# A change to a kernel

A Trainium2 kernel in raw Bass. Each change is traced through the code before it is run; then its result is given, and at the end why.

## The inputs

From the reference program:

~~~python
D_MODEL = 1024
BATCH = 1
SEQ = 256
DEPTH = 2
N_MIXERS = 2
N_A = (DEPTH + N_MIXERS - 1) // N_MIXERS
N_B = DEPTH // N_MIXERS
RWKV_HEAD = 64
RWKV_HEADS = D_MODEL // RWKV_HEAD
D_DECAY_LORA = max(32, int(round(1.8 * D_MODEL ** 0.5 / 32)) * 32)
D_AAA_LORA = max(32, int(round(1.8 * D_MODEL ** 0.5 / 32)) * 32)
D_MV_LORA = max(32, int(round(1.3 * D_MODEL ** 0.5 / 32)) * 32)
D_GATE_LORA = max(32, int(round(0.6 * D_MODEL ** 0.8 / 32)) * 32)
GN_EPS = RWKV_HEAD * 1e-5
ATT_HEADS = 16
ATT_HEAD_DIM = D_MODEL // ATT_HEADS
KV_LATENT = 128
IDX_HEADS = 8
IDX_DIM = 64
TOPK_MAX = 256
TOPK_DIV = 4
Q_BLOCK = 128
DSA_PROJ = ATT_HEADS * ATT_HEAD_DIM + KV_LATENT + IDX_HEADS * IDX_DIM + IDX_DIM + IDX_HEADS
REL_BUCKETS = 32
REL_MAX_DIST = 128
FFN_HIDDEN = -(-8 * D_MODEL // (3 * 256)) * 256
DEEPNORM_ALPHA = (2 * DEPTH) ** 0.25
DEEPNORM_BETA = (8 * DEPTH) ** -0.25
LN_EPS = 1e-5
DEPTH_2 = 4
N_MIXERS_2 = 3
N_FOX_LAYERS = (DEPTH_2 + 2) // 3
def setup_inputs(seed=0):
    out = dict(first_inputs(seed))
    for name, value in second_inputs(seed + 1).items():
        if name != "x":
            out[name + "_2"] = value
    return out
def setup_inputs(seed=0):
    import zlib
    import numpy as np
    out = dict(_drawn_inputs(seed))
    spreads = {}
    factors = {'rwkv_w1': 5.678,
     'rwkv_w2': 6.048,
     'rwkv_a1': 2.706,
     'rwkv_a2': 2.688,
     'rwkv_k_k': 5.525,
     'rwkv_k_a': 3.451,
     'rwkv_lnx_g': 4.338,
     'rwkv_lnx_b': 4.184,
     'dsa_kv_norm': 6.44,
     'fox_q_gain_2': 8.0,
     'fox_k_gain_2': 8.0,
     'gla_o_gain_2': 4.555,
     'gdn_o_gain_2': 5.702}
    for name, (base, spread) in spreads.items():
        noise = np.random.default_rng([zlib.crc32(name.encode()), seed]).standard_normal(out[name].shape)
        drawn = base * np.exp(spread * noise) if base else spread * noise
        out[name] = jnp.asarray(drawn.astype(out[name].dtype))
    for name, factor in factors.items():
        out[name] = (out[name] * factor).astype(out[name].dtype)
    return out
~~~

## The kernel

This version passes the check below. Parts that the changes do not touch are left out, as marked.

~~~python
from contextlib import ExitStack, contextmanager
import numpy as np
import concourse.bass as bass
from concourse import mybir
F32 = mybir.dt.float32
F32R = mybir.dt.float32r
U32 = mybir.dt.uint32
ALU = mybir.AluOpType
ACT = mybir.ActivationFunctionType
AX_X = mybir.AxisListType.X
P = 128
T = 256
NT = T // P
D = 1024
KD = D // P
COLS = 512
KG = 4
# ... lines 18 to 53 left out
    where, at = {}, 0
# ... lines 55 to 58 left out
class Core:
    def __init__(self, nc, a, ctx):
        self.nc, self.a, self.ctx = nc, a, ctx
        self.names = 0
        _, self.where = constants()
# ... lines 64 to 66 left out
        self.at = base
        self.x = self.fixed("x_res", [P, NT, D])
        self.con = self.fixed("con", [P, ncon])
        self.cols = self.fixed("cols", [P, 384])
# ... lines 71 to 74 left out
        self.s0 = self.at
# ... lines 76 to 80 left out
        self.s1 = self.hth_at
        self.s2 = top
        self.ps = ctx.enter_context(nc.psum_tensor("ps", [P, 8, COLS], F32))
# ... lines 84 to 87 left out
        self.direct = ctx.enter_context(nc.semaphore("w_raw_used"))
# ... lines 89 to 95 left out
    def fixed(self, name, shape, dt=F32):
# ... lines 97 to 100 left out
    def place(self, name, shape, offset, dt=F32):
        n = int(np.prod(shape[1:])) * 4
        assert offset + n <= 229344, (name, offset, n)
        self.names += 1
        return self.nc.alloc_sbuf_tensor_at(f"{name}_{self.names}", shape, dt, offset=offset)
# ... lines 106 to 112 left out
    def c(self, name, rows=P):
        at, w = self.where[name]
        return self.con[0:rows, at:at + w]
    def plan(self, name, w, blocks, direct=False):
        ktot = w.shape[0] // P
        job = []
        for cols in blocks:
            cols = cols if isinstance(cols, list) else [cols]
# ... lines 121 to 148 left out
    def issue_mod(self, sp, items):
        l, b = items[-1]
        self.issue(sp, self.mod[l, b][-1]["g"] + 1 + NRAW)
# ... lines 152 to 163 left out
        self.nc.vector.tensor_tensor(lo[:, s, 0:c["nk"], 0:c["width"]], self.raw[:, c["slot"], 0:c["nk"], 0:c["width"]],
                                     hi[:, s, 0:c["nk"], 0:c["width"]].bitcast(F32), ALU.subtract).then_inc(self.lo_done, 1)
    def keep_warm(self, n, bank=3, moving=None):
        moving = self.con[:, 0:COLS] if moving is None else moving
        for _ in range(n):
            self.nc.tensor.matmul(self.ps[:, bank, :], self.c("ident"), moving, start=True, stop=True)
# ... lines 170 to 208 left out
    def stage(self, name):
        nc = self.nc
        sems = {}
        def sem(what):
            if what not in sems:
                sems[what] = nc.alloc_semaphore(f"{name}_{what}", num=self.numbers.pop(0))
            return sems[what]
        with nc.Block() as block:
            yield block, sem
        if not self.at_end:
            numbers = [s.num for s in sems.values()]
            nc.clear_and_free_semaphores(list(sems.values()))
            self.numbers += self.cleared
            self.cleared = numbers
class Link:
    def __init__(self, eng, sem):
        self.eng, self.sem, self.n = eng, sem, 0
# ... lines 226 to 230 left out
    return ap.unsqueeze(len(ap.shape)).broadcast_to([*ap.shape, n])
def bc_out(ap, n):
    return ap.unsqueeze(1).broadcast_to([ap.shape[0], n, *ap.shape[1:]])
MU, NORM_W, COND = 0, 48, 80
# ... lines 235 to 245 stand in the diff
        if n >= 1:
            pe.wait_ge(sem("ada_part"), n)
        for c in core.mod[l, b]:
# ... lines 249 to 252 left out
                                          core.raw[:, c["slot"], j, :], start=(k < KG), stop=(k >= KG))
            r.then_inc(core.direct, 1)
    def pe_turn(self, pe, sem, n):
# ... lines 256 to 271 stand in the diff
        dve.wait_ge(sem("ada_turn"), len(self.items))
        n = 0
        while n < len(self.items):
# ... lines 275 to 279 left out
            core.nc.vector.scalar_tensor_tensor(core.modc[:, l, nb * b:nb * b + w], self.turned[:, nb * n:nb * n + w], one(b),
                                                core.cols[:, ADA_B + 48 * l + nb * b:ADA_B + 48 * l + nb * b + w],
                                                ALU.add, ALU.add).then_inc(sem("ada_cols"), 1)
            n = m
class AdaRows:
    def __init__(self, core, gate, columns, share, at):
        self.core, self.columns = core, columns
        self.items = [(gate, 2 * GT2), (gate, 2 * GT2 + 1)] + columns
        self.part = [core.gates[:, i * COLS:i * COLS + COLS] for i in range(2)]
        for _ in columns:
            self.part.append(core.place("ada_sum", [P, COLS], at)[:, :])
# ... lines 291 to 299 left out
        return sum(n for at, n in self.share.items() if at <= upto)
    def issue(self, sp, sem, upto):
        core = self.core
# ... lines 303 to 336 left out
    def turned(self, m):
        return self.core.ps[:, 7, 4 * m:4 * m + 4]
    def turn(self, pe, sem, lo, hi):
        for m in range(lo, hi):
# ... lines 341 to 344 left out
            r.then_inc(sem("ada_turn"), 1)
    def cols(self, dve, sem, lo, hi):
        core = self.core
        dve.wait_ge(sem("ada_turn"), hi)
        for m in range(lo, hi, 2):
            l, b = self.columns[m]
            one = 0.0 if b // 2 in (SH1, SH2) else 1.0
            core.nc.vector.scalar_tensor_tensor(core.modc[:, l, 4 * b:4 * b + 8], core.ps[:, 7, 4 * m:4 * m + 8], one,
                                                core.cols[:, ADA_B + 48 * l + 4 * b:ADA_B + 48 * l + 4 * b + 8],
                                                ALU.add, ALU.add).then_inc(sem("ada_cols"), 1)
def column(core, l, part):
    return core.modc[:, l, KD * part:KD * part + KD]
def stage_begin(core, items, h):
    nc, a, ps = core.nc, core.a, core.ps
    rows = core.place("rows", [P, 3, P], core.s0)
    cs = core.place("csig", [P, KD], core.s0 + 2048)
    crow = core.place("crow", [P, P], core.s0 + 2048 + 64)
    ada = Ada(core, core.s0 + 4096, items, 0, 1)
    scale, bias = column(core, 0, SC1), column(core, 0, SH1)
    rest = [c for l, b in items for c in core.mod[l, b]][-2]["g"]
    with core.stage("begin") as (block, sem):
        @block.sync
        def _(sp):
            def load(i, at, src):
                sp.dma_start(rows[at:at + src.shape[0], i, :], src).then_inc(sem("rows"), 16)
# ... lines 370 to 383 left out
        def _(pe):
            pe.wait_ge(sem("c"), 32)
            nc.tensor.transpose(ps[:, 3, 0:KD], crow[0:KD, :], core.c("ident", KD)[:, 0:KD]).then_inc(sem("c_turned"), 1)
            pe.wait_ge(sem("cond"), 1)
            ada.pe_sums(pe, sem, 0)
            pe.wait_ge(sem("ones"), 16)
            pe.wait_ge(sem("rows"), 16 * 6)
            for i, n in enumerate((80, P, 96)):
                r = nc.tensor.transpose(ps[:, 2, i * P:i * P + n], rows[0:n, i, :], core.c("ident", n)[:, 0:n])
            r.then_inc(sem("rows_turned"), 1)
            for n in range(1, len(items)):
                ada.pe_sums(pe, sem, n)
# ... lines 396 to 401 left out
                        r = nc.tensor.transpose(ps[:, 4 + b, j * T + t * P:j * T + t * P + P], core.x[:, t, k * P:k * P + P], core.c("ident"))
# ... lines 403 to 412 left out
                nc.scalar.copy(core.cols[:, i * P:i * P + n], ps[:, 2, i * P:i * P + n]).then_inc(sem("cols"), 1)
            for n in range(1, len(items)):
                ada.act_part(act, sem, n)
            act.wait_ge(sem("ada_cols"), 2)
# ... lines 417 to 427 left out
            dve.wait_ge(sem("cols"), 3)
            ada.dve_cols(dve, sem)
            dve.wait_ge(sem("ada_cols"), 2)
# ... lines 431 to 436 left out
class Splits:
    def __init__(self, core, names, ahead=None):
        self.core = core
# ... lines 440 to 444 left out
        core.rings = self.hi, self.lo
# ... lines 446 to 448 left out
        self.at = {c["g"]: n for n, c in enumerate(self.chunks)}
# ... lines 450 to 466 left out
class Turned:
    def __init__(self, core, split, src):
        self.core, self.split, self.src = core, split, src
        self.hi, self.lo = core.act_pair()
    def pe(self, pe, sem):
        nc, ps = self.core.nc, self.core.ps
# ... lines 473 to 476 left out
                    r = nc.tensor.transpose(ps[:, 4 + b, j * T + t * P:j * T + t * P + P], self.src[:, t, k * P:k * P + P], self.core.c("ident"))
# ... lines 478 to 497 left out
class Out:
    def __init__(self, core, tag, split, name, src, base=0, gate=None, tmp=None, sums=None):
        self.core, self.tag, self.split, self.src, self.base, self.gate, self.tmp, self.sums = core, tag, split, src, base, gate, tmp, sums
        self.job = core.jobs[name]
        self.e0, self.e1 = split.last(self.job[0]), split.last(self.job[1])
    def s(self, sem, what):
        return sem(f"{self.tag}_{what}")
    def bank(self, n, t):
        return 2 * ((self.base + n) % 2) + t
    def pe(self, pe, sem, between=None):
        core, s, y = self.core, self.split, self.src
# ... lines 509 to 513 left out
        elif self.gate:
            cols = column(core, *self.gate)
# ... lines 516 to 518 left out
                    r = core.nc.tensor.matmul(core.ps[:, 4 + h, j * P:j * P + P], cols[:, k:k + 1].broadcast_to([P, P]), core.c("ident"), start=True, stop=True)
# ... lines 520 to 538 left out
        core, nc = self.core, self.core.nc
# ... lines 540 to 553 left out
class Norm:
    def __init__(self, core, tag, out, name, at):
        self.core, self.tag, self.out, self.job, self.split = core, tag, out, core.jobs[name], out.split
# ... lines 557 to 571 left out
        core, nc, ps = self.core, self.core.nc, self.core.ps
# ... lines 573 to 575 left out
                r = nc.tensor.transpose(ps[:, 4 + 2 * t + h, j * P:j * P + P], src[:, t, k * P:k * P + P], core.c("ident"))
            r.then_inc(self.s(sem, "turn"), 1)
    def block(self, pe, sem, between):
        core, s = self.core, self.split
        core.mm_tiles(pe, self.job[0], s.hi, s.lo, self.hi, self.lo, lambda t: core.ps[:, self.out.bank(0, t), :], 2, None,
                      lambda t, k: pe.wait_ge(self.s(sem, "xlo"), 2 * t + k // 4), between)
    def bank(self, t, h, j):
        return self.core.ps[:, 4 + 2 * t + h, j * P:j * P + P]
    def scaled_high(self, act, sem, scale, t, h):
        act.wait_ge(self.s(sem, "turn"), 2 * t + h + 1)
# ... lines 586 to 620 left out
class Rms(Norm):
    def __init__(self, core, tag, out, name, scale, at):
        super().__init__(core, tag, out, name, at + 16384)
        self.scale = scale
        self.dump = core.place("squares", [P, NT, D], at + 8192)
# ... lines 626 to 662 left out
class LnRms(Norm):
    def __init__(self, core, tag, out, name, ln, scale, at, after):
        super().__init__(core, tag, out, name, at + 8192)
        self.ln, self.scale, self.after = ln, scale, after
        self.dump = core.place("squares", [P, NT, D], at)
        self.gb = core.place("ln_gb", [P, 2, D], self.mid)
# ... lines 669 to 718 left out
class Ln(Norm):
    def __init__(self, core, tag, out, name, ln, mod, at, after=None, sums=None):
        super().__init__(core, tag, out, name, at + 16384)
        self.ln, self.mod, self.after, self.sums = ln, mod, after, sums
# ... lines 723 to 736 left out
                    pe.wait_ge(sem("ada_cols"), 2)
# ... lines 738 to 750 left out
        act.wait_ge(self.s(sem, "turn"), 2 * t + h + 1)
# ... lines 752 to 777 left out
        nc, core = self.core.nc, self.core
        l, i = self.ln
        ml, sh, sc = self.mod
        at = KD * (2 * l + i)
# ... lines 782 to 795 left out
            dve.wait_ge(sem("ada_cols"), 2)
# ... lines 797 to 803 left out
        nc, core = self.core.nc, self.core
# ... lines 805 to 818 left out
    def __init__(self, core, norm, dst, side, scaled, silu=None):
        self.core, self.norm, self.dst, self.side, self.scaled, self.silu = core, norm, dst, side, scaled, silu
        self.split, self.job = norm.split, norm.job
# ... lines 822 to 824 left out
    def bank(self, n, t):
        return self.norm.out.bank(n, t)
    def pe(self, pe, sem):
        core, s, x = self.core, self.split, self.norm
# ... lines 829 to 840 left out
        at = 0
# ... lines 842 to 865 left out
    def __init__(self, core, norm, gh, gl, at):
        self.core, self.norm, self.hi, self.lo = core, norm, gh, gl
        self.split, self.job, self.nb = norm.split, norm.job, len(norm.job)
        self.act_s = core.place("ffn_s", [P, 2, NT, T], at)
        self.h_s = core.place("ffn_h", [P, 2, NT, T], at + 4096)
    def bank(self, n, t):
        return self.core.ps[:, self.norm.out.bank(n, t), :]
# ... lines 873 to 882 left out
        core, s, x = self.core, self.split, self.norm
# ... lines 884 to 895 left out
        nc, at = self.core.nc, self.split.first(self.job[0])
# ... lines 897 to 912 left out
        nc, at = self.core.nc, self.split.first(self.job[0])
# ... lines 914 to 934 left out
    def __init__(self, core, src, banks):
        self.core, self.src, self.banks = core, src, banks
        self.hi, self.lo = core.act_pair()
    def turn(self, pe, sem, t):
        core, nc, ps = self.core, self.core.nc, self.core.ps
# ... lines 940 to 942 left out
                r = nc.tensor.transpose(ps[:, self.banks[t] + h, j * P:j * P + P], self.src[:, t, k * P:k * P + P], core.c("ident"))
# ... lines 944 to 946 left out
    def bank(self, t, h):
        return self.core.ps[:, self.banks[t] + h, :].rearrange("p (k t) -> p k t", t=P)
# ... lines 949 to 956 left out
    def __init__(self, core, split, name, y):
        super().__init__(core, "y", split, name, y)
        self.list = [c for blk in self.job for c in blk]
    def bank(self, n, t):
        return 2 * (1 - t) + n % 2
    def part(self, pe, sem, m, t):
        core, s, c, y = self.core, self.split, self.list[m], self.src
# ... lines 964 to 973 left out
    def pe(self, pe, sem, between=None):
# ... lines 975 to 993 left out
def stage_seam(core, before, name, scale, at, dst, side, silu=None, ahead=None):
# ... lines 995 to 1010 left out
        def _(pe):
            if mixer is not None:
                mixer.pe(pe, sem, out)
            body.pe(pe, sem)
        @block.scalar
        def _(act):
            if mixer is not None:
                mixer.act(act, sem, split)
            body.act(act, sem)
        @block.vector
        def _(dve):
            if mixer is not None:
                mixer.dve(dve, sem, split)
            body.dve(dve, sem)
        @block.gpsimd
        def _(pool):
            if mixer is not None:
                mixer.pool(pool, sem)
            body.pool(pool, sem)
def stage_ffn(core, l, before, name, dst, side, scale=None, at=None, silu=None, ahead=None, bias=None):
    prev, y = before
    lead = core.s0 + 2 * 22528
# ... lines 1033 to 1043 left out
    sums = AdaRows(core, l, columns, share, gy + 8192)
# ... lines 1045 to 1083 left out
        def _(pe):
            body.pe(pe, sem)
        @block.scalar
        def _(act):
            body.act(act, sem)
        @block.vector
        def _(dve):
            body.dve(dve, sem)
        @block.gpsimd
        def _(pool):
            ln.pool(pool, sem)
            body.pool(pool, sem)
# ... lines 1096 to 1099 left out
    core.at_end = True
# ... lines 1101 to 1111 left out
        def _(pe):
            mixer.pe(pe, sem, out)
            out.pe(pe, sem)
        @block.scalar
        def _(act):
            mixer.act(act, sem, split)
            out.act(act, sem)
# ... lines 1119 to 1127 left out
    def __init__(self, core):
        o = core.s0
        self.r, self.k, self.v, self.lw, self.a, self.g = (
            core.place(n, [P, NT, D], o + 8192 * i) for i, n in enumerate(("r", "k", "v", "lw", "a", "g")))
        self.free = o + 6 * 8192
# ... lines 1133 to 1137 left out
    nc, a, ps = core.nc, core.a, core.ps
# ... lines 1139 to 1150 left out
    part = [slice(q * KG, q * KG + KG) for q in range(2)]
# ... lines 1152 to 1232 left out
def stage_rwkv_low(core, m, w, xs, low_w, key, at, free, later):
    nc, a, ps = core.nc, core.a, core.ps
# ... lines 1235 to 1249 left out
    with core.stage("rwkv_low") as (block, sem):
# ... lines 1251 to 1258 left out
            sp.dma_start(w["rows"][:, 2, :], a["rwkv_r_k"].rearrange("a h j -> a (h j)").broadcast_to([P, D])).then_inc(sem("r_k"), 16)
# ... lines 1260 to 1331 left out
        def _(pool):
            nc.gpsimd.tensor_tensor(st[:, 32:64], st[:, 32:64], core.c("mhalf")[:, 0:32], ALU.pow).then_inc(sem("rn"), 1)
        @block.vector
        def _(dve):
            link = Link(dve, sem("dve"))
# ... lines 1337 to 1352 left out
class MidMemory:
    def __init__(self, core, m, w):
        at, top = m.free, w["top"]
        self.gram = core.place("gram", [P, 2 * H64, 2 * P], at)
        at += 32768
        self.turned = core.place("turned", [P, 2 * NT, KD, 2, P], at)
# ... lines 1359 to 1371 left out
def stage_rwkv_mid(core, m, w, items):
    nc, ps = core.nc, core.ps
    mm = MidMemory(core, m, w)
    gram, turned, kgram, low, up, state = mm.gram, mm.turned, mm.kgram, mm.low, mm.up, mm.state
    Y, rows, bvg, gl = m.r, w["rows"], mm.bvg, m.g
    rhs = (m.a[:, 1, :], m.k[:, 1, :])
    ada = Ada(core, w["ada_at"], items, 6, 7)
    table = BiasTable(core)
    units = [(u // KD, u % KD) for u in range(NT * KD)]
# ... lines 1381 to 1390 left out
    with core.stage("rwkv_mid") as (block, sem):
# ... lines 1392 to 1395 left out
                sp.dma_start(rows[:, i, :], core.a[n].broadcast_to([P, D])).then_inc(sem("rows"), 16)
# ... lines 1397 to 1672 left out
        def _(dve):
# ... lines 1674 to 1694 left out
            for j in range(31):
                n, c = 31 - j, j + 1
                part = mm.tmp[:, 0:n * c].rearrange("p (r c) -> p r c", c=c)
# ... lines 1698 to 1788 left out
            ada.dve_cols(dve, sem)
# ... lines 1790 to 1803 left out
    def put(name, shape):
        nonlocal at
        w[name] = core.place(name, shape, at)
        at += -(-int(np.prod(shape[1:])) * 4 // 32) * 32
# ... lines 1808 to 1818 left out
AH = 16
LAT = 128
IH = 8
TOPK = 64
DSA_N = D + LAT + IH * 64 + 64 + IH
TAKEN = -3.0e38
ROW = 384
class BiasTable:
    def __init__(self, core):
        self.core = core
        self.u, self.relb = core.gates[0:AH, 0:ROW], core.gates[0:32, ROW:ROW + AH]
# ... lines 1830 to 1835 left out
    def act(self, act, sem):
        act.wait_ge(sem("u_mm"), 1)
        self.core.nc.scalar.copy(self.u, self.core.ps[0:AH, 7, 0:ROW]).then_inc(sem("u"), 1)
    def store(self, pool, sem):
# ... lines 1840 to 1843 left out
        gpsimd.dma_start(a["bias_rows"], a["bias_row"].unsqueeze(1).broadcast_to([AH, P, ROW])).then_inc(sem("row_copies"), 16)
# ... lines 1845 to 1848 left out
def pick(link, core, w, t):
# ... lines 1850 to 1857 left out
def score_sums(dve, link, core, w, t, ready):
    nk = P * (t + 1)
    for h in range(IH):
# ... lines 1861 to 1863 left out
        frm = w["relu"][:, slot, at:at + nk]
        link(core.nc.vector.scalar_tensor_tensor(w["score"][:, t, 0:nk], frm, w["wi"][:, t, h:h + 1], other, ALU.mult, ALU.add))
def dsa_sides(core, w, sums):
    nc, a, ps = core.nc, core.a, core.ps
    proj, st, ckv, kdup, kvn = w["proj"], w["st"], w["ckv"], w["kdup"], w["kvn"]
# ... lines 1869 to 1872 left out
            side[eng, n] = fn
        return add
    @on("sync", 0)
# ... lines 1876 to 1884 stand in the diff
        for t in range(NT):
            nc.scalar.activation(ckv[:, t, :], proj[:, t, c_kv:c_kv + LAT], ACT.Square, accum_out=st[:, t:t + 1]).then_inc(sem("ss"), 1)
    @on("dve", 0)
    def _(dve, sem):
        dve.wait_ge(sem("ss"), 2)
        nc.vector.tensor_scalar(st[:, 2:4], st[:, 0:2], 1.0 / LAT, RMS_EPS, ALU.mult, ALU.add).then_inc(sem("kms"), 1)
    @on("pool", 0)
    def _(pool, sem):
        pool.wait_ge(sem("kms"), 1)
        nc.gpsimd.tensor_tensor(st[:, 4:6], st[:, 2:4], core.c("mhalf")[:, 0:2], ALU.pow).then_inc(sem("krstd"), 1)
    @on("act", 1)
    def _(act, sem):
        act.wait_ge(sem("taken"), 2 * NT)
        for t in range(NT):
            for j in range(2):
                nc.scalar.copy(kdup[:, t, 64 * j:64 * j + 64], proj[:, t, c_ki:c_ki + 64]).then_inc(sem("kdup"), 1)
        for b, dst in enumerate((w["qit"][:, 0:2, :], w["qit"][:, 2:4, :], w["kc"][:, :, :])):
# ... lines 1902 to 1904 left out
        for b in range(2):
            nc.scalar.activation(w["relu"][:, b, :], ps[:, 4 + b, :], ACT.Relu).then_inc(sem("relu"), 1)
    @on("act", 2)
    def _(act, sem):
        for n, b in enumerate((6, 7, 4, 5)):
# ... lines 1910 to 1912 left out
            nc.scalar.activation(w["relu"][:, (n + 2) % 4, :], ps[:, b, :], ACT.Relu).then_inc(sem("relu"), 1)
    @on("dve", 1)
    def _(dve, sem):
        link = w["link"] = Link(dve, sem("dve"))
        dve.wait_ge(sem("taken"), 2 * NT)
        for t in range(NT):
            nc.vector.tensor_scalar(w["wi"][:, t, :], proj[:, t, c_wi:c_wi + IH], float(IH ** -0.5 * 64 ** -0.5), None,
# ... lines 1920 to 1922 left out
        for t in range(NT):
            nc.vector.scalar_tensor_tensor(ckv[:, t, :], proj[:, t, c_kv:c_kv + LAT], st[:, 4 + t:5 + t], kvn[:, :],
                                           ALU.mult, ALU.mult).then_inc(sem("ckv"), 1)
        sums.cols(dve, sem, 4, 6)
        dve.wait_ge(sem("wi"), NT)
        score_sums(dve, link, core, w, 0, lambda h: dve.wait_ge(sem("relu"), min(h + 1, 2)))
# ... lines 1929 to 1934 stand in the diff
            rows, at = slice(64 * (h % 2), 64 * (h % 2) + 64), (h - h0) // 2 * nk
            r = nc.tensor.matmul(ps[:, banks[h % 2], at:at + nk], w["qit"][rows, h // 2, t * P:t * P + P], w["kc"][rows, 0, 0:nk],
                                 start=True, stop=True)
# ... lines 1938 to 1940 left out
    def _(pe, sem):
        pe.wait_ge(sem("taken"), 2 * NT)
        sums.turn(pe, sem, 4, 6)
        for b in range(2):
            for j in range(2):
                for t in range(NT):
                    c0 = c_qi + (2 * b + j) * P
                    r = nc.tensor.transpose(ps[:, 4 + b, j * T + t * P:j * T + t * P + P], proj[:, t, c0:c0 + P], core.c("ident"))
            r.then_inc(sem("iturn"), 1)
        pe.wait_ge(sem("kdup"), 4)
        pe.wait_ge(sem("ckv"), 2)
        for j in range(2):
            for t in range(NT):
                r = nc.tensor.transpose(ps[:, 6, j * T + t * P:j * T + t * P + P], (kdup, ckv)[j][:, t, :], core.c("ident"))
        r.then_inc(sem("iturn"), 1)
    @on("pe", (2, 0, 1))
    def _(pe, sem):
        pe.wait_ge(sem("iout"), 3)
        scores(pe, sem, 0, (4, 5), 0)
    @on("pe", (2, 1, 0))
    def _(pe, sem):
        pe.wait_ge(sem("ada_cols"), 3)
        scores(pe, sem, 1, (6, 7), 0)
    @on("pe", (2, 1, 1))
    def _(pe, sem):
# ... lines 1966 to 2070 stand in the diff
            for n, (t, g) in enumerate(units):
# ... lines 2072 to 2077 stand in the diff
        def _(dve):
# ... lines 2079 to 2091 stand in the diff
                nc.vector.tensor_scalar(mx[:, 32 + 4 * n:36 + 4 * n], mx[:, 4 * n:4 * n + 4], -1.0, None, ALU.mult).then_inc(sem("nmax"), 1)
            def scaled(n):
                t, g = units[n]
                dve.wait_ge(sem("exp"), 4 * n + 4)
                nc.vector.reciprocal(sm[:, 32 + 4 * n:36 + 4 * n], sm[:, 4 * n:4 * n + 4]).then_inc(sem("rsum"), 1)
# ... lines 2097 to 2117 stand in the diff
            def exps(n):
                t, g = units[n]
                nk = P * (t + 1)
                act.wait_ge(sem("nmax"), n + 1)
                for j in range(4):
# ... lines 2123 to 2138 stand in the diff
    def put(name, shape):
        nonlocal at
        w[name] = core.place(name, shape, at)
        at += -(-int(np.prod(shape[1:])) * 4 // 32) * 32
    put("proj", [P, NT, DSA_N])
    put("o", [P, NT, D])
    put("bias", [P, AH, T])
    for name, shape in (("st", [P, 8]), ("wi", [P, NT, IH]), ("top", [P, NT, 8]), ("ckv", [P, NT, LAT]), ("kvn", [P, LAT]),
                        ("kc", [P, 2, T]), ("sel", [P, NT, T])):
        put(name, shape)
    lead = core.s0 + 2 * 22528
    assert at <= lead
    at = lead + 24832
    for name, shape in (("qit", [P, 4, T]), ("relu", [P, 4, COLS]), ("score", [P, NT, T]), ("work", [P, NT, T])):
        put(name, shape)
    w["kdup"] = core.place("kdup", [P, NT, P], lead + 24832 + 4096 + 3 * 2048)
# ... lines 2155 to 2174 stand in the diff
def fox_sides(core, w, i):
    nc, a, ps = core.nc, core.a, core.ps
    st, sq, gains, fb, lf, tmp = w["st"], w["sq"], w["gains"], w["fb"], w["lf"], w["tmp"]
    by_head = lambda x: x[:, :, :].rearrange("p i (h j) -> p (i h) j", j=P)
# ... lines 2179 to 2186 left out
    def _(sp, sem):
        sp.dma_start(w["grow"][0:1, :], a["fox_q_gain_2"][i:i + 1, :]).then_inc(sem("gain"), 16)
        sp.dma_start(w["grow"][1:2, :], a["fox_k_gain_2"][i:i + 1, :]).then_inc(sem("gain"), 16)
        sp.dma_start(fb[:, :], a["fox_b_f_2"][i:i + 1, :].broadcast_to([P, FH])).then_inc(sem("fb"), 16)
# ... lines 2191 to 2202 left out
    def _(act, sem):
        act.wait_ge(sem("f_abs"), 1)
        nc.scalar.activation(tmp[:, 1, :], tmp[:, 1, :], ACT.Exp, scale=-1.0).then_inc(sem("fe"), 1)
        act.wait_ge(sem("fe"), 1)
        nc.scalar.activation(tmp[:, 1, :], tmp[:, 1, :], ACT.Ln, bias=core.c("ones")[:, 0:1]).then_inc(sem("fe"), 1)
    @on("dve", 2)
    def _(dve, sem):
        dve.wait_ge(sem("fe"), 2)
        dve.wait_ge(sem("f"), 3)
        nc.vector.tensor_tensor(fl, tmp[:, 0, :], tmp[:, 1, :], ALU.subtract).then_inc(sem("lf"), 1)
    @on("pe", 2)
    def _(pe, sem):
        pe.wait_ge(sem("lf"), 1)
        pe.wait_ge(sem("ntri"), 2)
        nc.tensor.matmul(ps[0:FH, 6, 0:T], lf[:, 0, :], w["ntri"][:, :], start=True, stop=False)
        nc.tensor.matmul(ps[0:FH, 6, P:T], lf[:, 1, :], w["ntri"][:, 0:P], start=False, stop=True).then_inc(sem("ncum_mm"), 1)
    @on("act", 3)
    def _(act, sem):
        act.wait_ge(sem("ncum_mm"), 1)
        nc.scalar.copy(w["ncum"][0:FH, :], ps[0:FH, 6, 0:T]).then_inc(sem("ncum"), 1)
    @on("dve", 0)
    def _(dve, sem):
        nc.vector.tensor_copy(w["ntri"][:, 0:P], core.c("neg_tri")).then_inc(sem("ntri"), 1)
        nc.vector.memset(w["ntri"][:, P:T], -1.0).then_inc(sem("ntri"), 1)
    @on("pe", 1)
    def _(pe, sem):
        pe.wait_ge(sem("gain"), 32)
        nc.tensor.transpose(ps[:, 7, 0:2], w["grow"][0:2, :], core.c("ident", 2)[:, 0:2]).then_inc(sem("gt"), 1)
    def squares(s):
        def fn(act, sem):
            act.wait_ge(sem("taken"), NT * (2 * s + 3))
            if s == 0:
                act.wait_ge(sem("gt"), 1)
                nc.scalar.activation(gains[:, 0:1], ps[:, 7, 0:1], ACT.Copy, scale=float(P ** -0.5)).then_inc(sem("gains"), 1)
# ... lines 2237 to 2282 left out
    def turned(s):
# ... lines 2284 to 2298 left out
class FoxMix(Mixer):
    def __init__(self, core, w):
        self.core, self.w = core, w
        self.y = Tiles(core, w["o"], (0, 4))
        self.units = [(t, g) for t in range(NT) for g in range(2)]
    def bank(self, n):
        return (0, 1, 2, 0)[n]
# ... lines 2306 to 2310 left out
    def logits(self, pe, sem, n):
# ... lines 2312 to 2359 left out
    def act(self, act, sem, split):
        nc, lg, mx, sm = self.core.nc, self.w["lg"], self.w["mx"], self.w["sm"]
# ... lines 2362 to 2374 left out
    def moved(self, eng, copy, sem, n):
        t, pt = self.units[n][0], self.w["pt"]
# ... lines 2377 to 2381 left out
    def dve(self, dve, sem, split):
        nc, w = self.core.nc, self.w
        lg, mx, sm, o = w["lg"], w["mx"], w["sm"], w["o"]
# ... lines 2385 to 2393 left out
        def scaled(n):
# ... lines 2395 to 2399 left out
            cols = slice(g * COLS, g * COLS + COLS)
# ... lines 2401 to 2419 left out
def fox(core, layer, i, before):
    at = core.s0
    w = {}
    def put(name, shape):
        nonlocal at
        w[name] = core.place(name, shape, at)
        at += -(-int(np.prod(shape[1:])) * 4 // 32) * 32
    put("proj", [P, NT, FOX_N])
    proj, wide = w["proj"], in_width(FOX_N)
# ... lines 2429 to 2450 left out
LV = 256
GLA_N = 3 * D + 16
def gla_sides(core, w, i):
    nc, a, ps = core.nc, core.a, core.ps
    q, k, gl, la, tmp = w["q"], w["k"], w["gl"], w["la"], w["tmp"]
    ep, en, qt, kt, glt, up = w["ep"], w["en"], w["qt"], w["kt"], w["glt"], w["up"]
# ... lines 2457 to 2462 left out
    def _(sp, sem):
        sp.dma_start(w["rows"][:, :], a["gla_o_gain_2"][i:i + 1, :].broadcast_to([P, LV])).then_inc(sem("gain"), 16)
    @on("act", 6)
    def _(act, sem):
        act.wait_ge(sem("gain"), 16)
    @on("pool", 0)
    def _(pool, sem):
        nc.gpsimd.memset(up[0:32, :], 0.0).then_inc(sem("blank"), 1)
        pool.wait_ge(sem("blank"), 1)
        nc.gpsimd.dma_start(up[0:16, :], a["gla_w_gate_up_2"][i]).then_inc(sem("up"), 16)
        nc.gpsimd.dma_start(up[32:33, :], a["gla_b_gate_2"][i:i + 1, :]).then_inc(sem("up"), 16)
    @on("dve", 0)
    def _(dve, sem):
        nc.vector.memset(glt[0:32, :], 0.0).then_inc(sem("one"), 1)
        nc.vector.memset(glt[32:33, :], 1.0).then_inc(sem("one"), 1)
# ... lines 2478 to 2484 left out
    def _(act, sem):
        act.wait_ge(sem("glt_mm"), 1)
        act.wait_ge(sem("one"), 2)
        nc.scalar.copy(glt[0:16, :], ps[0:16, 4, 0:T]).then_inc(sem("glt"), 1)
# ... lines 2489 to 2511 left out
    def _(dve, sem):
        for t in range(NT):
            dve.wait_ge(sem("ln"), t + 1)
            nc.vector.scalar_tensor_tensor(la[:, t, :], ps[:, 5 + t, :], 0.0, tmp[:, t, :], ALU.min, ALU.subtract).then_inc(sem("la"), 1)
# ... lines 2516 to 2550 left out
    def _(act, sem):
        for b in range(LH):
            act.wait_ge(sem("qk_turn"), b + 1)
            nc.scalar.copy((qt, kt)[b // 2][:, 2 * (b % 2):2 * (b % 2) + 2, :], ps[:, 4 + b, :].rearrange("p (k t) -> p k t", t=T)).then_inc(sem("qk_out"), 1)
    return side
class GlaMix(Mixer):
    def __init__(self, core, w):
        self.core, self.w = core, w
        self.y = Tiles(core, w["o"], (0, 4))
# ... lines 2560 to 2604 left out
    def dve(self, dve, sem, split):
# ... lines 2606 to 2610 left out
        def scaled(t):
            dve.wait_ge(sem("rstd_o"), t + 1)
            dve.wait_ge(sem("gz"), t + 1)
            for c in range(2):
                for h in (2 * c, 2 * c + 1):
                    cols = slice(h * LV, h * LV + LV)
# ... lines 2617 to 2647 left out
def gla(core, layer, i, before):
    at = core.s0
    w = {}
    def put(name, shape):
        nonlocal at
        w[name] = core.place(name, shape, at)
        at += -(-int(np.prod(shape[1:])) * 4 // 32) * 32
    put("proj", [P, NT, GLA_N])
    put("o", [P, NT, D])
    proj, wide = w["proj"], in_width(GLA_N)
# ... lines 2658 to 2667 left out
    part = at
# ... lines 2669 to 2679 left out
GDN_N = CONV_N + VH * P + 2 * VH
CK = CONV_N // P
def gdn_sides(core, w, i):
# ... lines 2683 to 2695 left out
    def turned(act, sem, c):
# ... lines 2697 to 2913 left out
    def __init__(self, core, w, at):
        self.core, self.w, self.mm = core, w, GdnMemory(core, at)
        self.y = Tiles(core, w["o"], (0, 4))
# ... lines 2917 to 3293 left out
    def put(name, shape):
        nonlocal at
        w[name] = core.place(name, shape, at)
        at += -(-int(np.prod(shape[1:])) * 4 // 32) * 32
# ... lines 3298 to 3393 left out
~~~

## The check

Each version is built for the chip and then run in the instruction-level simulator with its race detector on. The run must end, and the outputs must be finite and agree with the reference within bounds. A version can fail by a data race, a semaphore race, a deadlock, NaN or inf, wrong values, a read of memory that it has not written, or a refusal by the build. The simulator fills memory that was never written with NaN and refuses most reads of bytes that still belong to an earlier tile.

## Change 1, to the kernel above

~~~diff
--- before.py
+++ after.py
@@ -235,11 +235,11 @@
 CONV, LN_G, LN_B, ADA_B = 128, 192, 224, 256
 SH1, SC1, GT1, SH2, SC2, GT2 = range(6)
 class Ada:
-    def __init__(self, core, at, items, sums, turn, turn_at=0):
-        self.core, self.items = core, items
+    def __init__(self, core, at, items, sums, turn, turn_at=0, depth=2):
+        self.core, self.items, self.depth = core, items, depth
         self.sums = core.ps[:, sums, :]
         self.turned = core.ps[:, turn, turn_at:turn_at + 4 * len(items)]
-        self.part = [core.place("ada_part", [P, COLS], at + 2048 * i) for i in range(min(2, len(items)))]
+        self.part = [core.place("ada_part", [P, COLS], at + 2048 * i) for i in range(min(depth, len(items)))]
     def pe_sums(self, pe, sem, n):
         core = self.core
         l, b = self.items[n]
@@ -256,16 +256,16 @@
         core = self.core
         pe.wait_ge(sem("ada_part"), n + 1)
         for j in range(COLS // P):
-            r = core.nc.tensor.matmul(self.turned[:, 4 * n + j:4 * n + j + 1], self.part[n % 2][:, j * P:j * P + P],
+            r = core.nc.tensor.matmul(self.turned[:, 4 * n + j:4 * n + j + 1], self.part[n % self.depth][:, j * P:j * P + P],
                                       core.c("ones")[:, 0:1], start=True, stop=True)
         r.then_inc(sem("ada_turn"), 1)
     def act_part(self, act, sem, n):
         core = self.core
         l, b = self.items[n]
         act.wait_ge(core.direct, core.mod[l, b][-1]["idx"] + 1)
-        if n >= 2:
-            act.wait_ge(sem("ada_turn"), n - 1)
-        core.nc.scalar.copy(self.part[n % 2][:, :], self.sums).then_inc(sem("ada_part"), 1)
+        if n >= self.depth:
+            act.wait_ge(sem("ada_turn"), n - self.depth + 1)
+        core.nc.scalar.copy(self.part[n % self.depth][:, :], self.sums).then_inc(sem("ada_part"), 1)
     def dve_cols(self, dve, sem):
         core, nb = self.core, COLS // P
         one = lambda b: 0.0 if b // 2 in (SH1, SH2) else 1.0
@@ -1876,9 +1876,11 @@
     def _(sp, sem):
         sp.dma_start(kvn[:, :], a["dsa_kv_norm"].broadcast_to([P, LAT])).then_inc(sem("kvn"), 16)
         sp.dma_start(w["uk"][:, :, :], a["dsa_w_uk"][0].rearrange("(k two) d c -> (two d) k c", two=2)).then_inc(sem("uk"), 16)
+        sp.dma_start(w["uv"][:, :, :], a["dsa_w_uv"][0].rearrange("h c d -> c h d")).then_inc(sem("uv"), 16)
     @on("sync", 1)
     def _(sp, sem):
         sp.wait_ge(sem("uk"), 16)
+        sp.wait_ge(sem("uv"), 16)
     @on("act", 0)
     def _(act, sem):
         act.wait_ge(sem("taken"), NT)
@@ -1929,6 +1931,7 @@
     @on("dve", 2)
     def _(dve, sem):
         pick(w["link"], core, w, 0)
+        score_sums(dve, w["link"], core, w, 1, lambda h: dve.wait_ge(sem("relu"), 3 + h % 2 + h // 4 * 2))
     def scores(pe, sem, t, banks, h0):
         nk, n = P * (t + 1), 8 // (t + 1)
         for h in range(h0, h0 + n):
@@ -1966,105 +1969,101 @@
         pe.wait_ge(sem("relu"), 2)
         scores(pe, sem, 1, (4, 5), 4)
     return side
-def stage_dsa_select(core, w, items):
+def stage_dsa_attend(core, w, items):
     nc, a, ps = core.nc, core.a, core.ps
-    ada = Ada(core, w["ada_at"], items, 0, 1)
-    with core.stage("dsa_select") as (block, sem):
+    proj, qt, kh, vh, uk, uv, ukt, kc = w["proj"], w["qt"], w["kh"], w["vh"], w["uk"], w["uv"], w["ukt"], w["kc"]
+    lg, bm, mx, sm, pt, o = w["lg"], w["bm"], w["mx"], w["sm"], w["pt"], w["o"]
+    units = [(t, g) for t in range(NT) for g in range(4)]
+    ada = Ada(core, core.s0, items, 5, 7, T, len(items))
+    k_banks = (7, 4, 6, 7)
+    bank = lambda n, j: 2 * (n % 2) + j % 2
+    cols = lambda j, nk: slice(j // 2 * T, j // 2 * T + nk)
+    out = lambda n: ps[:, 7 - n % 2, 0:T]
+    with core.stage("dsa_attend") as (block, sem):
         @block.sync
         def _(sp):
-            sp.dma_start(w["uv"][:, :, :], a["dsa_w_uv"][0].rearrange("h c d -> c h d")).then_inc(sem("uv"), 16)
             core.issue_mod(sp, items)
-            sp.wait_ge(sem("uv"), 16)
-        @block.tensor
-        def _(pe):
+        def heads_in(pe):
+            for b in range(2):
+                for j in range(4):
+                    r = nc.tensor.transpose(ps[:, (4, 6)[b], j * P:j * P + P], uk[:, 4 * b + j, :], core.c("ident"))
+                r.then_inc(sem("uk_turn"), 1)
             for b in range(KD // 2):
                 for j in range(2):
                     for t in range(NT):
                         k = 2 * b + j
-                        r = nc.tensor.transpose(ps[:, b, j * T + t * P:j * T + t * P + P], w["proj"][:, t, k * P:k * P + P], core.c("ident"))
-                r.then_inc(sem("turn"), 1)
-            for h in range(AH):
-                rows = slice(64 * (h % 2), 64 * (h % 2) + 64)
-                if h % 4 == 0:
-                    pe.wait_ge(sem("qt"), h // 4 + 1)
-                if h >= 4:
-                    pe.wait_ge(sem("ql"), h - 3)
-                nc.tensor.matmul(ps[:, 4 + h % 4, 0:T], w["uk"][rows, h // 2, :], w["qt"][rows, h // 2, :],
-                                 start=True, stop=True).then_inc(sem("ql_mm"), 1)
-            for n in range(len(items)):
-                ada.pe_sums(pe, sem, n)
-                if n:
-                    ada.pe_turn(pe, sem, n - 1)
-            ada.pe_turn(pe, sem, len(items) - 1)
-        @block.scalar
-        def _(act):
+                        r = nc.tensor.transpose(ps[:, b, j * T + t * P:j * T + t * P + P], proj[:, t, k * P:k * P + P], core.c("ident"))
+                r.then_inc(sem("q_turn"), 1)
+        def keys(pe):
             for b in range(KD // 2):
-                act.wait_ge(sem("turn"), b + 1)
-                nc.scalar.activation(w["qt"][:, 2 * b:2 * b + 2, :], ps[:, b, :].rearrange("p (k t) -> p k t", t=T), ACT.Copy,
-                                     scale=64 ** -0.5).then_inc(sem("qt"), 1)
-            for h in range(AH):
-                act.wait_ge(sem("ql_mm"), h + 1)
-                nc.scalar.copy(w["ql"][:, h, :], ps[:, 4 + h % 4, 0:T]).then_inc(sem("ql"), 1)
-            for n in range(len(items)):
-                ada.act_part(act, sem, n)
-        @block.vector
-        def _(dve):
-            link = Link(dve, sem("dve"))
-            score_sums(dve, link, core, w, 1, lambda h: None)
-            pick(link, core, w, 1)
-            ada.dve_cols(dve, sem)
-def stage_dsa_attend(core, w, items):
-    nc, ps = core.nc, core.ps
-    lg, bm, mx, sm, pt, ol, o = w["lg"], w["bm"], w["mx"], w["sm"], w["pt"], w["ol"], w["o"]
-    units = [(t, g) for t in range(NT) for g in range(4)]
-    ada = Ada(core, w["ada_at"], items, 5, 7, T)
-    with core.stage("dsa_attend") as (block, sem):
-        @block.sync
-        def _(sp):
-            core.issue_mod(sp, items)
+                pe.wait_ge(sem("ukt"), b // 2 + 1 if b < 2 else 2)
+                if b == 1:
+                    pe.wait_ge(sem("ukt"), 1)
+                if b == 3:
+                    pe.wait_ge(sem("kh"), 1)
+                for j in range(2):
+                    r = nc.tensor.matmul(ps[:, k_banks[b], j * T:j * T + T], ukt[:, 2 * b + j, :], kc[:, 1, :], start=True, stop=True)
+                r.then_inc(sem("k_mm"), 1)
+        def values_in(pe):
+            for b in range(4):
+                pe.wait_ge(sem("qt"), b + 1)
+                t, c = b // 2, b % 2
+                nc.tensor.matmul(ps[:, b, :], kc[:, 1, t * P:t * P + P], uv[:, 8 * c:8 * c + 8, :].rearrange("p h d -> p (h d)"),
+                                 start=True, stop=True).then_inc(sem("v_mm"), 1)
         def logits(pe, n):
             t, g = units[n]
             nk = P * (t + 1)
+            if n < 2:
+                pe.wait_ge(sem("vh"), 2 * n + 2)
+                pe.wait_ge(sem("kh"), 4)
+            else:
+                pe.wait_ge(sem("max"), 4 * (n - 1))
             for j in range(4):
-                if n >= 2:
-                    pe.wait_ge(sem("max"), 4 * (n - 1))
-                r = nc.tensor.matmul(ps[:, 2 * (n % 2) + j // 2, (j % 2) * T:(j % 2) * T + nk],
-                                     w["ql"][:, 4 * g + j, t * P:t * P + P], w["kc"][:, 1, 0:nk], start=True, stop=True)
-            r.then_inc(sem("logits"), 1)
+                rows, h = slice(64 * (j % 2), 64 * (j % 2) + 64), 4 * g + j
+                r = nc.tensor.matmul(ps[:, bank(n, j), cols(j, nk)], qt[rows, h // 2, t * P:t * P + P], kh[rows, h // 2, 0:nk],
+                                     start=True, stop=True)
+                if j >= 2:
+                    r.then_inc(sem("logits"), 1)
         def values(pe, n):
             t, g = units[n]
-            pe.wait_ge(sem("ol"), n + 1)
-            if n:
-                pe.wait_ge(sem("o"), n)
-            if n in (1, 3):
-                ada.pe_turn(pe, sem, n // 2)
+            pe.wait_ge(sem("pt"), n + 1)
+            if n >= 2:
+                pe.wait_ge(sem("o"), n - 1)
+            if n == 4:
+                pe.wait_ge(sem("ada_cols"), 2)
             for j in range(4):
-                r = nc.tensor.matmul(ps[:, 7, j * 64:j * 64 + 64], ol[:, j, :], w["uv"][:, 4 * g + j, :], start=True, stop=True)
+                for b in range(t + 1):
+                    r = nc.tensor.matmul(out(n)[:, j * 64:j * 64 + 64], pt[:, n % 2, b, j, :], vh[:, b, (4 * g + j) * 64:(4 * g + j) * 64 + 64],
+                                         start=(b == 0), stop=(b == t))
             r.then_inc(sem("o_mm"), 1)
         @block.tensor
         def _(pe):
+            ada.pe_sums(pe, sem, 0)
+            heads_in(pe)
+            keys(pe)
+            ada.pe_sums(pe, sem, 1)
+            values_in(pe)
             logits(pe, 0)
             for n, (t, g) in enumerate(units):
                 if n + 1 < len(units):
                     logits(pe, n + 1)
                 if n in (0, 2):
-                    ada.pe_sums(pe, sem, n // 2)
+                    ada.pe_sums(pe, sem, 2 + n // 2)
                 pe.wait_ge(sem("exp"), 4 * (n + 1))
                 if n:
                     pe.wait_ge(sem("pt"), n)
                 if n == 4:
-                    pe.wait_ge(sem("ada_part"), 2)
+                    pe.wait_ge(sem("ada_part"), len(items))
                 for b in range(t + 1):
                     for j in range(4):
                         r = nc.tensor.transpose(ps[:, 4 + b, j * P:j * P + P], lg[:, n % 2, j, b * P:b * P + P], core.c("ident"))
                 r.then_inc(sem("turn"), 1)
                 if n:
                     values(pe, n - 1)
-                pe.wait_ge(sem("pt"), n + 1)
-                for b in range(t + 1):
-                    r = nc.tensor.matmul(ps[:, 6, :], w["ckv"][:, b, :], pt[:, b, :, :].rearrange("p h t -> p (h t)"),
-                                         start=(b == 0), stop=(b == t))
-                r.then_inc(sem("ol_mm"), 1)
+                if n == 4:
+                    pe.wait_ge(sem("o"), 3)
+                    for i in range(len(items)):
+                        ada.pe_turn(pe, sem, i)
             values(pe, len(units) - 1)
         @block.gpsimd
         def _(pool):
@@ -2072,6 +2071,8 @@
                 nk = P * (t + 1)
                 if n >= 2:
                     pool.wait_ge(sem("max"), 4 * (n - 1))
+                if n == 4:
+                    pool.wait_ge(sem("dve"), TOPK // 8 * 2 + 2)
                 nc.gpsimd.tensor_tensor(bm[:, n % 2, :, 0:nk], w["bias"][:, 4 * g:4 * g + 4, T - nk:T],
                                         bc_out(w["sel"][:, t, 0:nk], 4), ALU.add).then_inc(sem("bm"), 1)
         @block.vector
@@ -2079,13 +2080,12 @@
             def top(n):
                 t, g = units[n]
                 nk = P * (t + 1)
-                dve.wait_ge(sem("logits"), n + 1)
+                dve.wait_ge(sem("logits"), 2 * n + 2)
                 dve.wait_ge(sem("bm"), n + 1)
                 if n >= 2:
                     dve.wait_ge(sem("turn"), n - 1)
                 for j in range(4):
-                    nc.vector.tensor_tensor_reduce(out=lg[:, n % 2, j, 0:nk],
-                                                   in0=ps[:, 2 * (n % 2) + j // 2, (j % 2) * T:(j % 2) * T + nk],
+                    nc.vector.tensor_tensor_reduce(out=lg[:, n % 2, j, 0:nk], in0=ps[:, bank(n, j), cols(j, nk)],
                                                    in1=bm[:, n % 2, j, 0:nk], scale=1.0, scalar=-3.0e38,
                                                    op0=ALU.add, op1=ALU.max, accum_out=mx[:, 4 * n + j:4 * n + j + 1]).then_inc(sem("max"), 1)
                 dve.wait_ge(sem("max"), 4 * n + 4)
@@ -2097,21 +2097,22 @@
                 dve.wait_ge(sem("o_mm"), n + 1)
                 dve.wait_ge(sem("rsum"), n + 1)
                 nc.vector.tensor_tensor(o[:, t, 4 * g * 64:4 * g * 64 + 4 * 64].rearrange("p (h d) -> p h d", d=64),
-                                        ps[:, 7, 0:4 * 64].rearrange("p (h d) -> p h d", d=64),
+                                        out(n).rearrange("p (h d) -> p h d", d=64),
                                         bc_in(sm[:, 32 + 4 * n:36 + 4 * n], 64), ALU.mult).then_inc(sem("o"), 1)
+            link = Link(dve, sem("dve"))
+            pick(link, core, w, 1)
             top(0)
             for n, (t, g) in enumerate(units):
                 if n + 1 < len(units):
                     top(n + 1)
                 dve.wait_ge(sem("turn"), n + 1)
-                if n:
-                    dve.wait_ge(sem("ol_mm"), n)
-                nc.vector.tensor_copy(pt[:, 0:t + 1, :, :].rearrange("p b h t -> p b (h t)"), ps[:, 4:5 + t, :]).then_inc(sem("pt"), 1)
-                if n == 4:
-                    dve.wait_ge(sem("o_mm"), n)
-                    ada.dve_cols(dve, sem)
+                if n >= 2:
+                    dve.wait_ge(sem("o_mm"), n - 1)
+                nc.vector.tensor_copy(pt[:, n % 2, 0:t + 1, :, :].rearrange("p b h t -> p b (h t)"), ps[:, 4:5 + t, :]).then_inc(sem("pt"), 1)
                 if n:
                     scaled(n - 1)
+                if n == 4:
+                    ada.dve_cols(dve, sem)
             scaled(len(units) - 1)
         @block.scalar
         def _(act):
@@ -2123,16 +2124,27 @@
                     nc.scalar.activation(lg[:, n % 2, j, 0:nk], lg[:, n % 2, j, 0:nk], ACT.Exp,
                                          bias=mx[:, 32 + 4 * n + j:33 + 4 * n + j],
                                          accum_out=sm[:, 4 * n + j:4 * n + j + 1]).then_inc(sem("exp"), 1)
+            ada.act_part(act, sem, 0)
+            for b in range(2):
+                act.wait_ge(sem("uk_turn"), b + 1)
+                nc.scalar.copy(ukt[:, 4 * b:4 * b + 4, :].rearrange("p k d -> p (k d)"), ps[:, (4, 6)[b], :]).then_inc(sem("ukt"), 1)
+            for b in range(KD // 2):
+                act.wait_ge(sem("q_turn"), b + 1)
+                nc.scalar.activation(qt[:, 2 * b:2 * b + 2, :], ps[:, b, :].rearrange("p (k t) -> p k t", t=T), ACT.Copy,
+                                     scale=64 ** -0.5).then_inc(sem("qt"), 1)
+            for b in range(KD // 2):
+                act.wait_ge(sem("k_mm"), b + 1)
+                nc.scalar.copy(kh[:, 2 * b:2 * b + 2, :], ps[:, k_banks[b], :].rearrange("p (k t) -> p k t", t=T)).then_inc(sem("kh"), 1)
+            ada.act_part(act, sem, 1)
+            for b in range(4):
+                act.wait_ge(sem("v_mm"), b + 1)
+                nc.scalar.copy(vh[:, b // 2, b % 2 * COLS:b % 2 * COLS + COLS], ps[:, b, :]).then_inc(sem("vh"), 1)
             exps(0)
             for n in range(len(units)):
                 if n + 1 < len(units):
                     exps(n + 1)
                 if n in (0, 2):
-                    ada.act_part(act, sem, n // 2)
-                act.wait_ge(sem("ol_mm"), n + 1)
-                if n:
-                    act.wait_ge(sem("o_mm"), n)
-                nc.scalar.copy(ol[:, :, :].rearrange("p h t -> p (h t)"), ps[:, 6, :]).then_inc(sem("ol"), 1)
+                    ada.act_part(act, sem, 2 + n // 2)
 def dsa(core, later, before):
     at = core.s0
     w = {}
@@ -2155,20 +2167,24 @@
     at = lead + 24832 + 8192 + 12288
     put("uk", [P, KD, LAT])
     assert at <= core.s1
+    w["uv"] = core.place("uv", [P, AH, 64], core.s0 + NT * DSA_N * 4)
     stage_ffn(core, 0, before, "dsa_in", lambda b, t: w["proj"][:, t, DSA_COLS[b][0]:sum(DSA_COLS[b])], lambda sums: dsa_sides(core, w, sums),
               bias=w["bias"])
-    put("uv", [P, AH, 64])
-    w["ada_at"] = at
-    assert at + 4096 <= core.s2
-    w["qt"], w["ql"] = core.place("qt", [P, KD, T], lead), core.place("ql", [P, AH, T], lead + 8192)
-    stage_dsa_select(core, w, later[0:2])
-    part = at
-    w["ada_at"] = core.s0
-    at = part
-    for name, shape in (("lg", [P, 2, 4, T]), ("bm", [P, 2, 4, T]), ("mx", [P, 64]), ("sm", [P, 64]), ("pt", [P, NT, 4, P]),
-                        ("ol", [P, 4, P])):
-        put(name, shape)
-    stage_dsa_attend(core, w, later[2:])
+    for n, name in enumerate(("qt", "kh")):
+        w[name] = core.place(name, [P, KD, T], lead + 8192 * n)
+    w["vh"] = core.place("vh", [P, NT, D], lead + 16384)
+    at = lead + 24832
+    put("ukt", [P, KD, P])
+    put("lg", [P, 2, 4, T])
+    assert at <= lead + 24832 + 12288
+    at = lead + 24832 + 16384
+    put("mx", [P, 64])
+    put("sm", [P, 64])
+    at = core.s1
+    put("bm", [P, 2, 4, T])
+    put("pt", [P, 2, NT, 4, P])
+    assert at <= core.s1 + 16384
+    stage_dsa_attend(core, w, later)
     return "dsa_out", w["o"]
 FH = 8
 FOX_N = 4 * D + FH
~~~

### Trace

1. The diff in order, without judgement.
- `Ada` gains `depth=2`; `part` has min(depth, items) buffers of 2048 bytes at `at + 2048 * i`, and the indices and the `ada_turn` wait use `depth`.
- `dsa_sides`, sync 0 and 1: the `uv` load and its wait move here.
- `dsa_sides`, dve 2: `score_sums` for t=1 moves here, with waits on `relu`.
- `stage_dsa_select` goes. `stage_dsa_attend` takes over q, key and value building (`heads_in`, `keys`, `values_in`) and 4 mod items; `Ada` is at `core.s0` with depth `len(items)`, sums in bank 5, turned in bank 7 from column 256.
- Logits read `qt`/`kh`; `values` reads `pt`/`vh` into bank 7 or 6; `ol` and `ol_mm` go; `pt` gets two slots.
- Pool waits on `dve` at n=4; DVE runs `pick` for t=1 first.
- ACT gains the `ukt`, `qt`, `kh`, `vh` copies and now makes four `act_part` calls.
- `dsa`: new placements of `uv`, `qt`, `kh`, `vh`, `ukt`, `lg`, `mx`, `sm`, `bm`, `pt`.

2. `Ada` itself. Other callers keep depth 2: `n >= 2` waits `ada_turn` n-1, and n-depth+1 = n-1. Unchanged. With depth 4 and items 0..3 no buffer is reused, so no wait is emitted. `pe_sums(n)` still waits `ada_part` n before refilling bank 5.

3. `score_sums` for t=1: waits are 3,4,3,4,5,6,5,6 for h=0..7. ACT 1 gives `relu` 2; ACT 2 adds bank 6 (slot 2) at 3, bank 7 (slot 3) at 4, bank 4 (slot 0) at 5, bank 5 (slot 1) at 6. `scores` puts h=0,2 in bank 6, 1,3 in 7, 4,6 in 4, 5,7 in 5. The counts agree. The slot line in `score_sums` is left out.

4. Layout near `lead`: `qt` 0..8192, `kh` 8192..16384, `vh` 16384..24576, below 24832. From lead+24832: `ukt` 0..4096 over the used-up `qit`, `lg` 4096..12288, then `score` 12288..14336 and `work` 14336..16384 intact for `pick`, `mx` and `sm` 16384..16896, `uk` at 20480. No live overlap there. `bm` and `pt` fill s1..s1+16384 exactly, as asserted.

5. `uv` at `core.s0 + NT * DSA_N * 4`: DSA_N = 1024+128+512+64+8 = 1736, so 13888 bytes, a multiple of 32; `uv` lies on the first 4096 bytes of `o`. It is read only in `values_in`; the first `o` write, `scaled(0)`, follows `o_mm` 1, which PE posts after those matmuls. Inside this stage that closes. What stood in those bytes during the FFN part is in left-out lines.

6. What stands at `core.s0` in the attend stage? `dsa` begins `at = core.s0`, and the first placement is `put("proj", [P, NT, DSA_N])`. So `proj` occupies s0..s0+13888: t=0 at 0..6944, t=1 at 6944..13888. `ada = Ada(core, core.s0, items, 5, 7, T, len(items))` puts its parts at s0, s0+2048, s0+4096, s0+6144. All four lie on `proj`. Formerly that address was used only after select had turned q out of `proj`; the turning now happens in this same stage.

7. Is the first part write ordered after the q transposes? PE's order is `ada.pe_sums(pe, sem, 0)`, then `heads_in`: eight `uk` transposes, then sixteen of `proj[:, t, k * P:k * P + P]`. For t=0, k=0..3 these read bytes 0..2048. ACT's order is `ada.act_part(act, sem, 0)` first. Its only wait is `act.wait_ge(core.direct, core.mod[l, b][-1]["idx"] + 1)`, met by `r.then_inc(core.direct, 1)` in `pe_sums(0)`, before any transpose. `n >= self.depth` is 0 >= 4, false. The copy then writes `self.part[0]`, s0..s0+2048, all partitions.

8. Could another wait close it? ACT's first `q_turn` wait stands after this copy, as does `uk_turn`. On PE, `heads_in` has no wait at all, so the transposes are not ordered before the copy nor after it. The Trainium skill's overview says engines run in parallel and synchronize only through semaphores; here none joins the two. The ACT copy of 512 columns starts as soon as `pe_sums(0)` finishes, while PE is still on the `uk` transposes and then q. Heads 0..7 of t=0 can be read over. A conflicting read and write of the same SBUF bytes is unordered on every schedule.

9. The other parts: `act_part(1)` writes s0+2048..4096, but ACT reaches it after `q_turn` 4, so all q reads are done. Parts 2 and 3 come later still. Only part 0 is exposed.

10. PSUM in the new code. `keys`: b=0 in bank 7 after `ukt` 1; b=1 in bank 4 after `ukt` 1, whose read freed it; b=2 in bank 6 after `ukt` 2; b=3 in bank 7 after `kh` 1. `values_in` bank b waits `qt` b+1. `logits(0)` waits `vh` 2 and `logits(1)` `vh` 4, freeing banks 0..3. Even and odd heads use different row tiles but different banks, as `j % 2` selects. These close.

11. Middle trip n=4: PE waits `ada_part` 4 before t=1 transposes use bank 5, then `values(3)` in bank 6, then `o` 3, so DVE has left bank 7, then four turns. `values(4)` waits `ada_cols` 2; the grouping lines in `dve_cols` are left out, but the begin stage waits the same 2. DVE's `scaled(3)` needs `o_mm` 4, posted before the turns: no cycle. Last trip: `values(7)` waits `pt` 8 and `o` 6, then `scaled(7)` waits `o_mm` 8. Pool's `dve` wait is 16+2 = 18; the body of `pick` is left out.

12. Weighing: the certain fault is ACT's write of `part[0]` onto `proj` bytes 0..2048 unordered with PE's q transposes. Damaged q could also show as wrong values, but the race detector meets the unordered pair first. The `uv` region and the count 18 stay unproved. The forecast is a data race in SBUF.

Verdict before the run: it fails with a data race (chance of passing: 5 in 100).

### Result

The version failed with a data race.

~~~text
RaceCondition: Single-core race (core 0)
WRITE(ada_part_110_5067) without proper synchronization with prior op READ(proj_55_2346) which is PE instruction #2253, but this WRITE is only synchronized with PE instructions through #2242.
Prior Instruction I-5112 :  PE Matmult out=[dt.float32@ps_set+256:[[4096, 128], [1, 128]]] in=[dt.float32@con_50_set:[[2724, 128], [1, 128]], dt.float32@proj_55_2346_set+128:[[3472, 128], [1, 128]]] start_tensor_calc=True stop_tensor_calc=True is_transpose=True tile_size=(128, 128) tile_position=(0, 0) 
Current Instruction I-5564 : ACT TensorCopy wait:S[w_raw_used]>=22 out=[dt.float32@ada_part_110_5067_set:[[512, 128], [1, 512]]] in=[dt.float32@ps_set+2560:[[4096, 128], [1, 512]]]  update:S[dsa_attend_ada_part]++1
~~~

## Trying a fix

Step 7 found it: the ACT write of `ada_part_110_5067` from bank 5 (`ps_set+2560`), held only by `w_raw_used` 22, meets PE #2253's read at `proj_55_2346_set+128`, the t=0, k=1 transpose. The write must follow `q_turn` 4; after the `qt` loop ACT has waited for it.

~~~diff
--- before.py
+++ after.py
@@ -2125,5 +2125,4 @@
                                          bias=mx[:, 32 + 4 * n + j:33 + 4 * n + j],
                                          accum_out=sm[:, 4 * n + j:4 * n + j + 1]).then_inc(sem("exp"), 1)
-            ada.act_part(act, sem, 0)
             for b in range(2):
                 act.wait_ge(sem("uk_turn"), b + 1)
@@ -2133,4 +2132,5 @@
                 nc.scalar.activation(qt[:, 2 * b:2 * b + 2, :], ps[:, b, :].rearrange("p (k t) -> p k t", t=T), ACT.Copy,
                                      scale=64 ** -0.5).then_inc(sem("qt"), 1)
+            ada.act_part(act, sem, 0)
             for b in range(KD // 2):
                 act.wait_ge(sem("k_mm"), b + 1)
~~~

Waiting for `q_turn` 4 covers all sixteen `proj` reads. Bank 5 keeps its sums meanwhile: `heads_in` and `keys` use banks 4, 6, 7 and 0 to 3, and `pe_sums(1)` still waits for `ada_part` 1. No cycle arises, because `heads_in` needs nothing and `keys` needs only `ukt` and `kh`. A second fault may still show: the count 18 on `dve`, the `ada_cols` grouping and the `uv` bytes during the FFN part rest on left-out lines. Chance of passing: 80 in 100.

The patched version passed the check.

The run confirms the order behind `q_turn`; the patched version was not run on a chip. The patch cures the fault and keeps all parts of the change. It orders slightly more than needed: `q_turn` 2 already covers the reads of bytes 0..2048. What it gives up is the overlap of the `part[0]` copy with the transposes; the `ukt` and `qt` copies run on ACT too, so for them only the order changes.

## Why change 1 failed

Two engines that touch the same SBUF bytes, one of them writing, need semaphores, directly or through other engines, that order the first access before the second. The Trainium skill's overview gives the rule: engines join only through semaphores, and unsynced access is a real hazard, so a chip could read overwritten q; not run. Before the change, `stage_dsa_select` had turned q out of `proj` before the attend stage used `core.s0`.

The trace in hindsight. Steps 6 to 8 decided it. Step 9's finding that parts 1 to 3 are safe agrees with the patched version, which leaves them where they were.

Steps 3, 5 and 11 left open the slot line, the FFN part's use of the `uv` bytes, the grouping in `dve_cols` and the body of `pick`. The patched version keeps those lines and passes, which settles them for the simulator only.

To carry over. When two stages are merged, check each scratch buffer that was laid over an input the earlier stage had finished reading: name what orders the last read of those bytes before the first write, now that the stage boundary is gone; between two engines that is a wait.
